# Shift term of the two late-normalised projections: computed from the raw fp32 weights in column-tiled matmuls, with a pooled tile for the shift vector

A Trainium2 kernel in raw Bass, reviewed for correctness before it was run.

## The reference

~~~python
import jax, jax.numpy as jnp
from jax import lax
import numpy as np
D_MODEL = 2048
BATCH = 1
SEQ = 256
DEPTH = 1
CTX_LEN = 256
GRID_W = 64
HEAD_DIM = 128
ATT_W = (3 * D_MODEL) // 4
N_Q_HEADS = ATT_W // HEAD_DIM
N_KV_HEADS = 4
Q_PER_KV = N_Q_HEADS // N_KV_HEADS
KV_W = N_KV_HEADS * HEAD_DIM
FNET_W = D_MODEL // 4
N_FNET_GROUPS = 4
FNET_GROUP = FNET_W // N_FNET_GROUPS
ROPE_THETA = 10000.0
ROPE_AXIS_DIM = HEAD_DIM // 2
ROPE_NFREQ = ROPE_AXIS_DIM // 2
Q_BLOCK = 128
EPS = 1e-6
OFF_Q = 0
OFF_K = OFF_Q + ATT_W
OFF_V = OFF_K + KV_W
OFF_ZA = OFF_V + KV_W
OFF_UB = OFF_ZA + ATT_W
OFF_ZB = OFF_UB + FNET_W
OFF_GA = OFF_ZB + FNET_W
OFF_GB = OFF_GA + D_MODEL
IN_W = OFF_GB + D_MODEL
R_ZA = 0
R_UB = OFF_UB - OFF_ZA
R_ZB = OFF_ZB - OFF_ZA
R_GA = OFF_GA - OFF_ZA
R_GB = OFF_GB - OFF_ZA
def _rmsnorm(x, g):
    xf = x.astype(jnp.float32)
    y = xf * lax.rsqrt(jnp.mean(xf * xf, axis=-1, keepdims=True) + EPS)
    return (y * g.astype(jnp.float32)).astype(x.dtype)
def _modulate(h, shift, scale):
    return h * (1 + scale) + shift
def _heads(p, lo, n_heads):
    b, n, _ = p.shape
    return p[..., lo:lo + n_heads * HEAD_DIM].reshape(b, n, n_heads, HEAD_DIM)
def _axial_rope_tables(n_tokens):
    rows = n_tokens // GRID_W
    row_pos = jnp.repeat(jnp.arange(rows, dtype=jnp.float32), GRID_W)
    col_pos = jnp.tile(jnp.arange(GRID_W, dtype=jnp.float32), rows)
    inv = ROPE_THETA ** (-jnp.arange(ROPE_NFREQ, dtype=jnp.float32) / ROPE_NFREQ)
    ang = jnp.stack([row_pos[:, None] * inv, col_pos[:, None] * inv], axis=1)
    return jnp.cos(ang), jnp.sin(ang)
def _rope(x, cos, sin):
    b, n, h, _ = x.shape
    xf = x.astype(jnp.float32).reshape(b, n, h, 2, 2, ROPE_NFREQ)
    x1, x2 = xf[..., 0, :], xf[..., 1, :]
    cc, ss = cos[None, :, None], sin[None, :, None]
    out = jnp.stack([x1 * cc - x2 * ss, x2 * cc + x1 * ss], axis=-2)
    return out.reshape(b, n, h, HEAD_DIM).astype(x.dtype)
def _attention(q, k, v):
    b, n = q.shape[:2]
    nblk = n // Q_BLOCK
    qb = q.reshape(b, nblk, Q_BLOCK, N_KV_HEADS, Q_PER_KV, HEAD_DIM).transpose(1, 0, 2, 3, 4, 5)
    def block(qi):
        s = jnp.einsum('bqhgd,bkhd->bhgqk', qi, k, preferred_element_type=jnp.float32)
        w = jax.nn.softmax(s, axis=-1).astype(v.dtype)
        return jnp.einsum('bhgqk,bkhd->bqhgd', w, v)
    o = lax.map(block, qb)
    return o.transpose(1, 0, 2, 3, 4, 5).reshape(b, n, ATT_W)
def _fourier_mix(u):
    b, n, _ = u.shape
    ug = u.astype(jnp.float32).reshape(b, n, N_FNET_GROUPS, FNET_GROUP)
    y = jnp.fft.fftn(ug, axes=(1, 3), norm="ortho").real
    return y.reshape(b, n, FNET_W).astype(u.dtype)
def _merge(p_rest, attn, w_pa, w_pb, w_o):
    z_a = p_rest[..., R_ZA:R_UB]
    u_b = p_rest[..., R_UB:R_ZB]
    z_b = p_rest[..., R_ZB:R_GA]
    g_a = jax.nn.sigmoid(p_rest[..., R_GA:R_GB])
    g_b = jax.nn.sigmoid(p_rest[..., R_GB:])
    y_a = (attn * jax.nn.silu(z_a)) @ w_pa
    y_b = (_fourier_mix(u_b) * jax.nn.silu(z_b)) @ w_pb
    return (g_a * y_a + g_b * y_b) @ w_o
def first_inputs(seed: int = 0) -> dict:
    key = jax.random.key(seed)
    ks = jax.random.split(key, 16)
    f32 = jnp.float32
    nrm = lambda k, shape, s: jax.random.normal(k, shape, f32) * s
    return {
        "x": nrm(ks[0], (BATCH, SEQ, D_MODEL), 1.0),
        "c": nrm(ks[1], (BATCH, D_MODEL), 1.0),
        "ctx": nrm(ks[2], (BATCH, CTX_LEN, D_MODEL), 1.0),
        "c_ctx": nrm(ks[3], (D_MODEL,), 1.0),
        "w_ada": nrm(ks[4], (DEPTH, D_MODEL, 3 * D_MODEL), D_MODEL ** -0.5),
        "b_ada": nrm(ks[5], (DEPTH, 3 * D_MODEL), 0.01),
        "norm_g": 1.0 + nrm(ks[6], (DEPTH, D_MODEL), 0.01),
        "w_in": nrm(ks[7], (DEPTH, D_MODEL, IN_W), D_MODEL ** -0.5),
        "q_norm_g": 1.0 + nrm(ks[8], (DEPTH, HEAD_DIM), 0.01),
        "k_norm_g": 1.0 + nrm(ks[9], (DEPTH, HEAD_DIM), 0.01),
        "w_proj_a": nrm(ks[10], (DEPTH, ATT_W, D_MODEL), ATT_W ** -0.5),
        "w_proj_b": nrm(ks[11], (DEPTH, FNET_W, D_MODEL), FNET_W ** -0.5),
        "w_out": nrm(ks[12], (DEPTH, D_MODEL, D_MODEL), D_MODEL ** -0.5),
        "final_g": 1.0 + nrm(ks[13], (D_MODEL,), 0.01),
    }
def first_block(x, c, ctx, c_ctx, w_ada, b_ada, norm_g, w_in, q_norm_g, k_norm_g,
              w_proj_a, w_proj_b, w_out, final_g):
    n_lat = x.shape[1]
    cos, sin = _axial_rope_tables(n_lat)
    q_scale = HEAD_DIM ** -0.5
    silu_c = jax.nn.silu(c)
    silu_cc = jax.nn.silu(c_ctx)
    xs, cs = x, ctx
    for l in range(DEPTH):
        last = l == DEPTH - 1
        w_l = w_in[l]
        shift, scale, gate = jnp.split(silu_c @ w_ada[l] + b_ada[l], 3, axis=-1)
        shift_c, scale_c, gate_c = jnp.split(silu_cc @ w_ada[l] + b_ada[l], 3, axis=-1)
        h = _modulate(_rmsnorm(xs, norm_g[l]), shift[:, None], scale[:, None])
        hc = _modulate(_rmsnorm(cs, norm_g[l]), shift_c, scale_c)
        pc_kv = hc @ w_l[:, OFF_K:OFF_ZA]
        kc = _rmsnorm(_heads(pc_kv, 0, N_KV_HEADS), k_norm_g[l])
        vc = _heads(pc_kv, KV_W, N_KV_HEADS)
        p = h @ w_l
        q = _rope(_rmsnorm(_heads(p, OFF_Q, N_Q_HEADS), q_norm_g[l]), cos, sin) * q_scale
        k = _rope(_rmsnorm(_heads(p, OFF_K, N_KV_HEADS), k_norm_g[l]), cos, sin)
        v = _heads(p, OFF_V, N_KV_HEADS)
        attn = _attention(q, jnp.concatenate([k, kc], axis=1), jnp.concatenate([v, vc], axis=1))
        y = _merge(p[..., OFF_ZA:], attn, w_proj_a[l], w_proj_b[l], w_out[l])
        new_xs = xs + gate[:, None] * y
        if not last:
            qc = _rmsnorm(_heads(hc @ w_l[:, OFF_Q:OFF_K], 0, N_Q_HEADS), q_norm_g[l]) * q_scale
            attn_c = _attention(qc, kc, vc)
            yc = _merge(hc @ w_l[:, OFF_ZA:], attn_c, w_proj_a[l], w_proj_b[l], w_out[l])
            cs = cs + gate_c * yc
        xs = new_xs
    return _rmsnorm(xs, final_g)
SB_HEADS = 16
SB_HEAD_DIM = 128
SB_BLOCK = 128
GDN_HEADS = 16
GDN_K_DIM = 128
GDN_V_DIM = 128
GDN_CONV = 4
GDN_CHUNK = 64
D_FF = -(-8 * D_MODEL // (3 * 256)) * 256
D_SB = SB_HEADS * SB_HEAD_DIM
D_GDN_K = GDN_HEADS * GDN_K_DIM
D_GDN_V = GDN_HEADS * GDN_V_DIM
D_GDN_QKV = 2 * D_GDN_K + D_GDN_V
IN_SPLITS = (D_SB, D_SB, D_SB, D_GDN_QKV, D_GDN_V, GDN_HEADS, GDN_HEADS, D_MODEL, D_MODEL)
IN_OFFSETS = tuple(int(o) for o in np.cumsum(IN_SPLITS)[:-1])
D_IN = int(sum(IN_SPLITS))
def _rms(x, w):
    xf = x.astype(jnp.float32)
    return xf * lax.rsqrt(jnp.mean(xf * xf, axis=-1, keepdims=True) + EPS) * w.astype(jnp.float32)
def _l2norm(x):
    return x * lax.rsqrt(jnp.sum(x * x, axis=-1, keepdims=True) + EPS)
def _heads_2(t, n, d):
    b, s, _ = t.shape
    return t.reshape(b, s, n, d).transpose(0, 2, 1, 3)
def _merge_heads(t):
    b, n, s, d = t.shape
    return t.transpose(0, 2, 1, 3).reshape(b, s, n * d)
def _causal_depthwise_conv(x, w):
    return lax.conv_general_dilated(
        x, w[:, None, :].astype(x.dtype), window_strides=(1,), padding=[(GDN_CONV - 1, 0)],
        dimension_numbers=('NWC', 'WIO', 'NWC'), feature_group_count=x.shape[-1])
def _stick_breaking(q, k, v):
    s_len, d = q.shape[2], q.shape[3]
    scale = d ** -0.5
    outs = []
    for i in range(s_len // SB_BLOCK):
        q0 = i * SB_BLOCK
        kend = q0 + SB_BLOCK
        z = jnp.einsum('bhqd,bhkd->bhqk', q[:, :, q0:kend], k[:, :, :kend]) * scale
        causal = jnp.arange(kend)[None, :] < (q0 + jnp.arange(SB_BLOCK))[:, None]
        log_1m = jnp.where(causal, jax.nn.log_sigmoid(-z), 0.0)
        after = lax.cumsum(log_1m, axis=3, reverse=True) - log_1m
        w = jnp.where(causal, jnp.exp(jax.nn.log_sigmoid(z) + after), 0.0)
        outs.append(jnp.einsum('bhqk,bhkd->bhqd', w, v[:, :, :kend]))
    return jnp.concatenate(outs, axis=2)
def _gated_delta_rule(q, k, v, g, beta):
    b, h, s_len, dk = q.shape
    dv = v.shape[-1]
    n, c = s_len // GDN_CHUNK, GDN_CHUNK
    q = q.reshape(b, h, n, c, dk)
    k = k.reshape(b, h, n, c, dk)
    v = v.reshape(b, h, n, c, dv)
    g = g.reshape(b, h, n, c)
    beta = beta.reshape(b, h, n, c)
    gc = jnp.cumsum(g, axis=-1)
    tril = jnp.tril(jnp.ones((c, c), dtype=bool))
    stril = jnp.tril(jnp.ones((c, c), dtype=bool), k=-1)
    diff = gc[..., :, None] - gc[..., None, :]
    decay = jnp.where(tril, jnp.exp(jnp.where(tril, diff, 0.0)), 0.0)
    kk = jnp.einsum('bhnrd,bhnid->bhnri', k, k)
    m = jnp.eye(c, dtype=q.dtype) + jnp.where(stril, beta[..., :, None] * kk * decay, 0.0)
    solve = lambda rhs: lax.linalg.triangular_solve(m, rhs, left_side=True, lower=True, unit_diagonal=True)
    w_v = solve(beta[..., None] * v)
    w_k = solve((beta * jnp.exp(gc))[..., None] * k)
    attn = jnp.einsum('bhnrd,bhnid->bhnri', q, k) * decay
    q_g = q * jnp.exp(gc)[..., None]
    k_dec = k * jnp.exp(gc[..., -1:] - gc)[..., None]
    g_last = jnp.exp(gc[..., -1])
    def step(state, xs):
        w_v_c, w_k_c, q_g_c, attn_c, k_dec_c, g_last_c = xs
        u = w_v_c - jnp.einsum('bhcd,bhde->bhce', w_k_c, state)
        o = jnp.einsum('bhcd,bhde->bhce', q_g_c, state) + jnp.einsum('bhcj,bhje->bhce', attn_c, u)
        state = g_last_c[..., None, None] * state + jnp.einsum('bhcd,bhce->bhde', k_dec_c, u)
        return state, o
    mv = lambda t: jnp.moveaxis(t, 2, 0)
    state0 = jnp.zeros((b, h, dk, dv), dtype=q.dtype)
    _, o = lax.scan(step, state0, (mv(w_v), mv(w_k), mv(q_g), mv(attn), mv(k_dec), mv(g_last)))
    return jnp.moveaxis(o, 0, 2).reshape(b, h, s_len, dv)
def second_inputs(seed: int = 0) -> dict:
    key = jax.random.key(seed)
    ks = jax.random.split(key, 20)
    f32 = jnp.float32
    nrm = lambda k, shape, s: jax.random.normal(k, shape, f32) * s
    gain = lambda k, shape: 1.0 + 0.02 * jax.random.normal(k, shape, f32)
    dt = jnp.exp(jax.random.uniform(ks[10], (DEPTH, GDN_HEADS), f32, np.log(1e-3), np.log(1e-1)))
    return {
        'x': nrm(ks[0], (BATCH, SEQ, D_MODEL), 1.0),
        'c': nrm(ks[1], (BATCH, D_MODEL), 1.0),
        'w_mod': nrm(ks[2], (DEPTH, D_MODEL, 6 * D_MODEL), 0.5 * D_MODEL ** -0.5),
        'b_mod': nrm(ks[3], (DEPTH, 6 * D_MODEL), 0.02),
        'norm1_w': gain(ks[4], (DEPTH, D_MODEL)),
        'w_in': nrm(ks[5], (DEPTH, D_MODEL, D_IN), D_MODEL ** -0.5),
        'q_norm_w': gain(ks[6], (DEPTH, SB_HEAD_DIM)),
        'k_norm_w': gain(ks[7], (DEPTH, SB_HEAD_DIM)),
        'conv_w': nrm(ks[8], (DEPTH, GDN_CONV, D_GDN_QKV), GDN_CONV ** -0.5),
        'a_log': jnp.log(jax.random.uniform(ks[9], (DEPTH, GDN_HEADS), f32, 1.0, 16.0)),
        'dt_bias': dt + jnp.log(-jnp.expm1(-dt)),
        'o_norm_w': gain(ks[11], (DEPTH, GDN_V_DIM)),
        'p_a': nrm(ks[12], (DEPTH, D_SB, D_MODEL), D_SB ** -0.5),
        'p_b': nrm(ks[13], (DEPTH, D_GDN_V, D_MODEL), D_GDN_V ** -0.5),
        'w_out': nrm(ks[14], (DEPTH, D_MODEL, D_MODEL), D_MODEL ** -0.5),
        'norm2_w': gain(ks[15], (DEPTH, D_MODEL)),
        'w_gate': nrm(ks[16], (DEPTH, D_MODEL, D_FF), D_MODEL ** -0.5),
        'w_up': nrm(ks[17], (DEPTH, D_MODEL, D_FF), D_MODEL ** -0.5),
        'w_down': nrm(ks[18], (DEPTH, D_FF, D_MODEL), D_FF ** -0.5),
    }
def second_block(x, c, w_mod, b_mod, norm1_w, w_in, q_norm_w, k_norm_w, conv_w, a_log, dt_bias,
              o_norm_w, p_a, p_b, w_out, norm2_w, w_gate, w_up, w_down):
    f32 = jnp.float32
    bsz, s_len, _ = x.shape
    h = x.astype(f32)
    c_act = jax.nn.silu(c.astype(f32))
    for l in range(DEPTH):
        mod = c_act @ w_mod[l].astype(f32) + b_mod[l].astype(f32)
        shift1, scale1, gate1, shift2, scale2, gate2 = [t[:, None, :] for t in jnp.split(mod, 6, axis=-1)]
        u = _rms(h, norm1_w[l]) * (1.0 + scale1) + shift1
        proj = u @ w_in[l].astype(f32)
        qa, ka, va, qkv_b, z_b, b_b, a_b, gate_a, gate_b = jnp.split(proj, IN_OFFSETS, axis=-1)
        qa = _rms(_heads_2(qa, SB_HEADS, SB_HEAD_DIM), q_norm_w[l])
        ka = _rms(_heads_2(ka, SB_HEADS, SB_HEAD_DIM), k_norm_w[l])
        va = _heads_2(va, SB_HEADS, SB_HEAD_DIM)
        o_a = _merge_heads(_stick_breaking(qa, ka, va))
        qkv_b = jax.nn.silu(_causal_depthwise_conv(qkv_b, conv_w[l]))
        qb, kb, vb = jnp.split(qkv_b, (D_GDN_K, 2 * D_GDN_K), axis=-1)
        qb = _l2norm(_heads_2(qb, GDN_HEADS, GDN_K_DIM)) * (GDN_K_DIM ** -0.5)
        kb = _l2norm(_heads_2(kb, GDN_HEADS, GDN_K_DIM))
        vb = _heads_2(vb, GDN_HEADS, GDN_V_DIM)
        beta = jax.nn.sigmoid(b_b).transpose(0, 2, 1)
        g = (-jnp.exp(a_log[l].astype(f32)) * jax.nn.softplus(a_b + dt_bias[l].astype(f32))).transpose(0, 2, 1)
        o_b = _gated_delta_rule(qb, kb, vb, g, beta)
        o_b = _rms(o_b, o_norm_w[l]) * jax.nn.silu(_heads_2(z_b, GDN_HEADS, GDN_V_DIM))
        o_b = _merge_heads(o_b)
        merged = (jax.nn.sigmoid(gate_a) * (o_a @ p_a[l].astype(f32))
                  + jax.nn.sigmoid(gate_b) * (o_b @ p_b[l].astype(f32)))
        h = h + gate1 * (merged @ w_out[l].astype(f32))
        u = _rms(h, norm2_w[l]) * (1.0 + scale2) + shift2
        ff = jax.nn.silu(u @ w_gate[l].astype(f32)) * (u @ w_up[l].astype(f32))
        h = h + gate2 * (ff @ w_down[l].astype(f32))
    return h.astype(x.dtype)
def setup_inputs(seed=0):
    out = dict(first_inputs(seed))
    for name, value in second_inputs(seed + 1).items():
        if name != "x":
            out[name + "_2"] = value
    return out
def reference(
    x, c, ctx, c_ctx, w_ada, b_ada, norm_g, w_in, q_norm_g, k_norm_g, w_proj_a, w_proj_b, w_out,
    final_g, c_2, w_mod_2, b_mod_2, norm1_w_2, w_in_2, q_norm_w_2, k_norm_w_2, conv_w_2,
    a_log_2, dt_bias_2, o_norm_w_2, p_a_2, p_b_2, w_out_2, norm2_w_2, w_gate_2, w_up_2,
    w_down_2,
):
    x = first_block(
        x, c, ctx, c_ctx, w_ada, b_ada, norm_g, w_in, q_norm_g, k_norm_g, w_proj_a, w_proj_b,
        w_out, final_g,
    )
    return second_block(
        x, c_2, w_mod_2, b_mod_2, norm1_w_2, w_in_2, q_norm_w_2, k_norm_w_2, conv_w_2, a_log_2,
        dt_bias_2, o_norm_w_2, p_a_2, p_b_2, w_out_2, norm2_w_2, w_gate_2, w_up_2, w_down_2,
    )
_drawn_inputs = setup_inputs
def setup_inputs(seed=0):
    import zlib
    import numpy as np
    out = dict(_drawn_inputs(seed))
    spreads = {}
    factors = {'ctx': 3.473,
     'b_ada': 8.0,
     'norm_g': 8.0,
     'q_norm_g': 8.0,
     'k_norm_g': 8.0,
     'final_g': 5.395,
     'b_mod_2': 2.756,
     'norm1_w_2': 8.0,
     'q_norm_w_2': 26.307,
     'k_norm_w_2': 28.749,
     'o_norm_w_2': 8.0,
     'norm2_w_2': 8.0}
    for name, (base, spread) in spreads.items():
        noise = np.random.default_rng([zlib.crc32(name.encode()), seed]).standard_normal(out[name].shape)
        drawn = base * np.exp(spread * noise) if base else spread * noise
        out[name] = __import__('jax').numpy.asarray(drawn.astype(out[name].dtype))
    for name, factor in factors.items():
        out[name] = (out[name] * factor).astype(out[name].dtype)
    return out
~~~

## The kernel before

This version passed the check below.

Parts that the change does not touch are left out, as marked.

~~~python
import itertools
from collections import deque
from contextlib import ExitStack
import numpy as np
import concourse.bass as bass
from concourse import mybir
ACT = mybir.ActivationFunctionType
ALU = mybir.AluOpType
AX = mybir.AxisListType
F32 = mybir.dt.float32
F32R = mybir.dt.float32r
BF16 = mybir.dt.bfloat16
I32 = mybir.dt.int32
EPS = 1e-6
QS = 128 ** -0.5
NR, NH, NL = 7, 5, 4
HEADS = 5
S_PLACE = [(1, 1), (2, 2)] + [(j, p) for j in range(3, 9) for p in (2, 5)]
KV_FIRST = 7
S_LATE = 2
V_LATE, Z_LATE = 1, 1
R_Q, R_GATE, R_OUT, R_MIX, R_PROJ, R_FF = 1.08, 1.08, 1.0, 0.3, 1.0, 1.0
CALLS = 4
MARGIN = 1.2
FIRST_MARGIN = 0.3
AHEAD = 3
LOADS = 8
GROUPS = [(0, 1), (1, 1)] + [(k, 2) for k in range(2, 16, 2)]
C_C, C_CC, C_C2, C_BADA, C_NG, C_FG, C_BMOD, C_N1, C_N2 = 0, 16, 32, 48, 96, 112, 128, 224, 240
C_QG, C_KG, C_QN, C_KN, C_ON, C_EPS, C_E2, C_SEL, C_CONV = 256, 257, 258, 259, 260, 261, 262, 264, 272
C_E32 = C_CONV + 192
N_COLS = C_E32 + 32
M_SX, M_AX, M_SC, M_AC, M_GATE, M_MOD, M_A1, M_A2, M_ON, M_FG = 0, 1, 2, 3, 4, 5, 11, 12, 13, 14
K_ID, K_ONE, K_CT, K_ST, K_DFT, K_CS = 0, 128, 256, 512, 768, 1792
N_K1 = 2048
# ... lines 36 to 45 left out
class Queue:
    def __init__(self, done, tail):
        self.ops, self.done, self.seen, self.time, self.tail = [], done, {}, 0.0, tail
    def wait(self, tokens):
        self.time = max(self.time, expected(tokens))
        for count, value, _ in tokens:
            if self.seen.get(count, 0) < value:
                self.seen[count] = value
                self.ops.append((count, value))
    def put(self, fn, needs, tell=True, cost=0.1):
        self.wait(needs)
        self.time += cost
        if not tell:
            self.ops.append(fn)
# ... lines 60 to 71 left out
class Store:
    def __init__(self, items, reserve=0):
        self.free = deque((x, []) for x in items)
        self.reserve = reserve
        self.leaving, self.left = [], []
    def take(self):
        while len(self.free) <= self.reserve:
            yield None
        return self.free.popleft()
    def give(self, item, tokens):
        to = self.left if any(item is x for x in self.leaving) else self.free
        to.append((item, tokens))
    def retire(self, items):
        self.leaving = items
        old, self.free = self.free, deque()
        for x in old:
            self.give(*x)
def block_kernel(nc, src, out):
    es = ExitStack()
    sem = lambda name: Count(es.enter_context(nc.semaphore(name)))
    base = 16512
    place = lambda name, shape, dtype, at: nc.alloc_sbuf_tensor_at(name, shape, dtype, offset=base + at)
    at = 0
    RAW = [place(f"raw{i}", [128, 1024], F32, at + 4096 * i) for i in range(NR)]
    at += 4096 * NR
    HI = [place(f"whi{i}", [128, 1024], F32R, at + 4096 * i) for i in range(NH)]
    at += 4096 * NH
    LO = [place(f"wlo{i}", [128, 1024], F32R, at + 4096 * i) for i in range(NL)]
    at += 4096 * NL
    a_h = at
    HL = place("act", [128, 2, 2, 16, 256], F32R, at)
    H, L = HL[:, 0, :, :, :], HL[:, 1, :, :, :]
    at += 65536
    a_c = at
    XC = place("xc", [128, 16, 512], F32, a_c)
    KT = place("k_t", [128, 4, 512], F32, a_c)
    V = place("v_tok", [128, 4, 512], F32, a_c + 8192)
    PB = [place(f"prob{i}", [128, 2, 512], F32, a_c + 16384 + 4096 * i) for i in range(2)]
    PTB = [place(f"prob_t{i}", [128, 4, 256], F32, a_c + 24576 + 4096 * i) for i in range(2)]
    MHL = place("m_act", [128, 2, 16, 256], F32R, a_c)
    MH, ML = MHL[:, 0, :, :], MHL[:, 1, :, :]
    XS = place("xs", [128, 16, 256], F32, a_h + 16384)
    TX2 = [place(f"tx2_{i}", [128, 512], F32, a_c + 2048 * i) for i in range(4)]
    TX = [place(f"tx{i}", [128, 256], F32, a_c + 8192 + 1024 * i) for i in range(8)]
    MA = place("merge_a", [128, 16, 256], F32, a_c)
    OB = place("out_b", [128, 16, 256], F32, a_c + 16384)
    HR = place("h_res", [128, 16, 256], F32, a_c + 16384)
    FHL = place("ff_act", [128, 2, 6, 256], F32R, a_c)
    FH, FL = FHL[:, 0, :, :], FHL[:, 1, :, :]
    at += 32768
    ACC = place("acc", [128, 2048], F32, at)
    CW = place("c_wide", [128, 16, 32], F32, at)
    at += 8192
    a_k = at
    K1 = place("k1", [128, N_K1], F32, a_k)
    K2 = place("k2", [128, N_K2 - 256], F32, a_k + 1024)
    KB = place("kb", [128, 256], BF16, a_k + 1024 + 4 * (N_K2 - 256))
    at += 8192
    COLS = place("cols", [128, N_COLS], F32, at)
    at += 4 * N_COLS
    MOD = place("mod", [128, 16, 16], F32, at)
    at += 1024
    ONER = place("one_r", [128, 128], F32R, at + 384)
    CA = place("c_act", [128, 2, 16], F32, at + 256)
    TRIR = place("tri_r", [128, 128], F32R, at + 384 + 512)
    at += 384 + 1024
    BETA = place("beta", [128, 2, 16], F32, at)
    G = place("g", [128, 2, 16], F32, at + 128)
    GB = place("g_bias", [128, 3, 16], F32, at + 256)
    EA = place("ea", [128, 16], F32, at + 448)
    DTB = place("dtb", [128, 16], F32, at + 512)
    at += 576
    SM = [place(f"small{i}", [128, 8], F32, at + 32 * i) for i in range(32)]
    at += 1024
    SH = place("shift", [128, 16, 2], F32R, at)
    at += 128
    T2 = [place(f"t2_{i}", [128, 512], F32, at + 2048 * i) for i in range(6)]
    T2R = [place(f"t2r_{i}", [128, 512], F32R, at + 2048 * i) for i in range(6)]
    T2R += [place(f"tx2r_{i}", [128, 512], F32R, a_c + 2048 * i) for i in range(4)]
    def rounded(tile):
        return next(r for t, r in zip(T2 + TX2, T2R) if t is tile)
    at += 2048 * 6
    n1 = (229344 - base - at) // 1024
    T1 = [place(f"t1_{i}", [128, 256], F32, at + 1024 * i) for i in range(n1)]
    PS = [es.enter_context(nc.psum_tensor(f"ps{i}", [128, 512], F32)) for i in range(8)]
    spill = src["spill"]
    scratch = src["scratch"]
    PE, AC, DV, GP, SP = (Queue(sem(n), tail) for n, tail in
                          (("pe", 0.22), ("act", 0.12), ("dve", 0.12), ("pool", 0.02), ("sp", 0.1)))
    raw_in = [sem(f"raw_in{i}") for i in range(NR)]
    banks = Store(PS)
    t1 = Store(T1)
    t2 = Store(T2)
    small = Store(SM)
    pstore, ptstore = Store(PB), Store(PTB)
    swaps = Store([sem(f"swap{i}") for i in range(4)])
    ident = K1[:, K_ID:K_ID + 128]
    ones = K1[:, K_ONE:K_ONE + 128]
    one = K1[:, K_ONE:K_ONE + 1]
    col = lambda i, n=1: COLS[:, i:i + n]
    eps = col(C_EPS)
    def k2(i, n=128):
        return K2[:, i - 256:i - 256 + n]
    def size(x):
        n = 1
        for d in x.shape[1:]:
            n *= d
        return n
    psum = lambda x: isinstance(x.tensor, bass.PSumTensorHandle)
    column = lambda x: x is not None and not isinstance(x, float)
    table = ["tanh"]
    def ln_table():
        if table[0] != "ln":
            table[0] = "ln"
            AC.put(lambda e: e.preload_act_table_set("natural_log_exp_and_others"), [], tell=False, cost=1.28)
    def act(o, i, func, needs, scale=1.0, bias=None, accum=None):
        kw = {"scale": scale}
        load = 0.0
        if func == ACT.Ln:
            ln_table()
        elif func == ACT.Tanh and table[0] != "tanh":
            table[0], load = "tanh", 1.29
        if bias is not None:
            kw["bias"] = bias
        if accum is not None:
            kw["accum_out"] = accum
        cost = load + (0.05 if psum(i) else 0.11) + size(o) / 1210 + 0.09 * (column(scale) + column(bias) + (accum is not None))
        return AC.put(lambda e: e.activation(o, i, func, **kw), needs, cost=cost)
    def copy(o, i, needs, scale=1.0):
        return act(o, i, ACT.Copy, needs, scale=scale)
    def copy_v(o, i, needs):
        return DV.put(lambda e: e.tensor_copy(o, i), needs, cost=0.07 + size(o) * (0.00104 if psum(i) else 0.00052))
    def tt(o, a, b, op, needs, q=None):
        return (q or DV).put(lambda e: e.tensor_tensor(o, a, b, op), needs, cost=max(0.4, size(o) * 0.0036) if q else 0.07 + size(o) * 0.00104)
    def ts(o, a, s1, op0, needs, s2=None, op1=None, q=None):
        cost = 0.4 if q else (0.07 + 0.06 * column(s1) + size(o) * (0.00104 if psum(a) else 0.00052))
        if op1 is None:
            return (q or DV).put(lambda e: e.tensor_scalar(o, a, s1, None, op0), needs, cost=cost)
        return (q or DV).put(lambda e: e.tensor_scalar(o, a, s1, s2, op0, op1), needs, cost=cost)
    def stt(o, a, s, b, op0, op1, needs, accum=None):
        kw = {} if accum is None else {"accum_out": accum}
        return DV.put(lambda e: e.scalar_tensor_tensor(o, a, s, b, op0, op1, **kw), needs,
                      cost=0.07 + size(o) * 0.00104 + 0.06 * column(s))
    def mm(o, w, x, start, stop, needs=(), tell=False, cost=None):
        cost = cost or 2 * max(0.107, size(o) / 1200) if x.dtype == F32 else cost or size(o) / 2265 + 0.005
        return PE.put(lambda e: e.matmul(o, w, x, start=start, stop=stop), needs, tell, cost)
    def flip(o, i, needs=(), tell=False):
        return PE.put(lambda e: e.transpose(o, i, ident), needs, tell, 0.109)
    def flip_blocks(o, i, needs):
        return DV.put(lambda e: e.transpose(o, i), needs, cost=0.1 + size(o) * 0.00104)
    def dma(o, i, count, needs=(), q=None):
        q = q or SP
# ... lines 224 to 226 left out
        return count.add(16, q.time + 2.0)
    def lo_part(o, full, hi, needs):
        return tt(o, full, hi.bitcast(F32), ALU.subtract, needs)
    spare = [FIRST_MARGIN]
    def hop(tokens):
        if expected(tokens) > PE.time + 0.05:
            yield [(c, v, when - spare[0]) for c, v, when in tokens]
    def split(kt, s, full, needs, scale=1.0):
# ... lines 235 to 238 left out
        if scale == 1.0:
            u = lo_part(l, full, h, needs + t)
        else:
            u = stt(l, full, scale, h.bitcast(F32), ALU.mult, ALU.subtract, needs + t)
        return t + u
    def mm_hi(u, w, rhs, first, needs):
# ... lines 245 to 248 left out
        else:
            mm(both(u.bank[:, :]), w, x, first, False, needs)
    def mm_lo(u, w, rhs, last, needs, tell):
        o = u.out if u.width == 512 else u.bank[:, 256:512]
        return mm(o, w, rhs[1], False, last, needs, tell=tell)
    def join(bank, tok):
        x, f = yield from t1.take()
# ... lines 256 to 262 left out
    U, W = pair(0), pair(1)
# ... lines 264 to 314 left out
    def grab_bank():
        n = 0
        while not banks.free:
            rest()
            n += 1
            assert n < 900, "no bank"
        return banks.free.popleft()
    banks.reserve = 1
    stream = []
    ring = {"hi": 0, "raw": 0}
    class Unit:
        def __init__(self, width, rhs, after, gate=None):
# ... lines 327 to 333 left out
    def gemm(name, weights, pieces, rhs, after, width=256, kt0=0, gate=None):
        u = Unit(width, rhs, after, gate)
        k = 0
        n = sum(pieces)
        for p in pieces:
            add({"kind": "G", "src": weights(k, p), "cols": 128 * p, "unit": u,
                 "kts": list(range(k, k + p)), "last": n - 1, "kt0": kt0})
            k += p
        return u
    pe_free = {}
    raw_free = {}
    def issue(i):
        it = stream[i]
        if it["kind"] in "GSBM":
            r = ring["raw"]
            ring["raw"] += 1
            it["raw"] = r
            s = r % NR
            needs = raw_free[r - NR] if r >= NR else []
            dst = RAW[s][:, 0:it["cols"]]
            if "shape" in it:
                dst = dst.rearrange("p (a b) -> p a b", a=it["shape"])
            it["in"] = dma(dst, it["src"], raw_in[s], needs)
        elif it["kind"] == "L":
            it["run"]()
    def prepare(i):
        it = stream[i]
        kind = it["kind"]
        if kind in "GB":
            n = ring["hi"]
            ring["hi"] += 1
            it["n"] = n
            c = it["cols"]
            raw = RAW[it["raw"] % NR][:, 0:c]
            hi, lo = HI[n % NH][:, 0:c], LO[n % NL][:, 0:c]
            t = copy(hi, raw, it["in"] + (pe_free["hi", n - NH] if n >= NH else []))
            u = lo_part(lo, raw, hi, it["in"] + t + (pe_free["lo", n - NL] if n >= NL else []))
            it["hi"], it["lo"] = t, u
            raw_free[it["raw"]] = t + u
        elif kind == "M":
            kt, half = it["kt"], it["half"]
            raw = RAW[it["raw"] % NR][:, 0:1024]
            a = ACC[:, 1024 * half:1024 * half + 1024]
            w = CA[:, it["vec"], kt:kt + 1]
            key = ("acc", half)
            if kt == 0:
                t = ts(a, raw, w, ALU.mult, it["in"] + state.get(key, []) + state["c_act"])
            else:
                t = stt(a, raw, w, a, ALU.mult, ALU.add, it["in"] + state[key])
            state[key] = t
            raw_free[it["raw"]] = t
    state = {"start": True}
    def piece(it):
        kind = it["kind"]
        if kind == "G":
            run_gemm(it)
        elif kind == "X":
            it["run"]()
        elif kind in "SBF":
            it["pe"](it)
        if kind in "GSBF":
            step()
    def ready(rhs, kt):
        n = 0
        while True:
            x = rhs(kt)
            if x[1] is not None:
                return x
            rest()
            n += 1
            assert n < 2000, "operand is never queued"
    def run_gemm(it):
        u = it["unit"]
        n = it["n"]
        hi, lo = HI[n % NH], LO[n % NL]
        if u.bank is None:
            n_ = 0
            while u.gate and not u.gate():
                rest()
                n_ += 1
                assert n_ < 2000, "gate stays shut"
            u.bank, free = grab_bank()
            PE.wait(free)
        PE.wait(it["hi"])
        count = 0
        for j, kt in enumerate(it["kts"]):
            x, needs = ready(u.rhs, it["kt0"] + kt)
            mm_hi(u, hi[:, 128 * j:128 * j + 128], x, kt == 0, needs)
            count += 2
            if count >= CALLS:
                step()
                count = 0
        last = None
        for j, kt in enumerate(it["kts"]):
            x, needs = u.rhs(it["kt0"] + kt)
            w = lo[:, 128 * j:128 * j + 128]
            end = j == len(it["kts"]) - 1
            last = mm_lo(u, w, x, kt == it["last"], it["lo"], end)
            count += 1
            if count >= CALLS and not end:
                step()
                count = 0
        pe_free[("hi", n)] = pe_free[("lo", n)] = last
        if it["kts"][-1] == it["last"]:
            u.after(u.bank, last)
    def together(units, weights, **more):
        units = [Unit(*u) for u in units]
        out = []
        for k in range(0, 16, 4):
            out.append([{"kind": "B", "src": weights(i, 2, slice(128 * k, 128 * k + 512)), "shape": 2, "cols": 1024,
                         "pe": run_group, "units": units[i:i + 2], "kts": range(k, k + 4), **more}
                        for i in range(0, len(units), 2)])
        return out
    def run_group(it):
        n = it["n"]
        hi, lo = HI[n % NH], LO[n % NL]
        last = None
        at = 0
        for u in it["units"]:
            if it["kts"][0] == 0:
                u.bank, free = grab_bank()
                PE.wait(free)
            for kt in it["kts"]:
                x, needs = ready(u.rhs, kt)
                w = slice(at, at + 128)
                mm_hi(u, hi[:, w], x, kt == 0, needs + it["hi"])
                if "late" in it:
                    mm_shift(it["late"], it["units"].index(u), kt, hi[:, w], lo[:, w], it["lo"])
                last = mm_lo(u, lo[:, w], x, kt == 15, it["lo"], kt == it["kts"][-1])
                at += 128
                if kt != it["kts"][-1]:
                    step()
            if kt == 15:
                u.after(u.bank, last)
            step()
        pe_free[("hi", n)] = pe_free[("lo", n)] = last
        if "late" in it:
            for kt in it["kts"]:
                state["used", it["late"], kt] = last
            if kt == 15:
                start(shift_sums(it["late"], last))
    def mm_shift(name, i, kt, hi, lo, needs):
        if kt == 0 and i == 0:
            while ("shift", name) not in state:
                rest()
            state["sums", name], free = grab_bank()
            PE.wait(free + state["shift", name])
        o = state["sums", name][:, 2 * i:2 * i + 2]
        mm(o, hi, SH[:, kt, :], kt == 0 and i == 0, False, cost=0.06)
        mm(o, lo, SH[:, kt, :], False, kt == 15 and i == 1, needs, cost=0.06)
    def shift_sums(name, tok):
        sm, f = yield from small.take()
        yield from hop(tok + f)
        bank = state["sums", name]
        k = copy_v(sm[:, 0:4], bank[:, 0:4], tok + f)
        banks.give(bank, k)
        state["offset", name] = sm, tt(sm[:, 4:6], sm[:, 0:4:2], sm[:, 1:4:2], ALU.add, k)
    def join_late(name, i, bank, tok):
        x, a = yield from join(bank, tok)
        while ("root", name) not in state or ("offset", name) not in state:
            yield None
        r, k = state["root", name]
        sm, t = state["offset", name]
        yield from hop(a + k)
        a = tt(x[:, :], x[:, :], r, ALU.mult, a + k)
        yield from hop(a + t)
        a = act(x[:, :], x[:, :], ACT.Identity, a + t, bias=sm[:, 4 + i:5 + i])
        state["fixed", name] = state.get(("fixed", name), []) + [a]
        if len(state["fixed", name]) == 2:
            small.give(sm, a)
        return x, a
    def scaled(name, pair, n, x, slot, needs, free):
        while ("scale", name) not in state:
            yield None
        needs = needs + state["scale", name] + free
        a = MOD[:, slot, n:n + 1]
        yield from hop(needs)
        h = copy(pair[0](n), x, needs, scale=a)
        yield from hop(h)
        l = stt(pair[1](n), x, a, pair[0](n).bitcast(F32), ALU.mult, ALU.subtract, h)
        operand["raw " + name, n] = h + l
    def hasty(i, k):
        return state["start"] and k > max(i, 0) + 1 and stream[k]["kind"] == "B"
    def early(it):
        if it["kind"] == "B":
            return expected(it["in"]) <= PE.time and (ring["hi"] < NL or ("lo", ring["hi"] - NL) in pe_free)
        return it["kind"] == "S"
    def flow():
        n = len(stream)
        at = after = 0
        for i in range(-LOADS, n):
            while at <= min(i + LOADS, n - 1):
                if stream[at]["kind"] in "GSBM" and ring["raw"] >= NR and ring["raw"] - NR not in raw_free:
                    break
                issue(at)
                at += 1
            first = i >= 0 and stream[i]["kind"] == "X"
            if first:
                piece(stream[i])
            while after < n and (after <= i + AHEAD and not hasty(i, after) or after < at and early(stream[after])):
                prepare(after)
                after += 1
            if i >= 0 and not first:
                piece(stream[i])
        stream.clear()
# ... lines 539 to 542 left out
    def act_c():
        cols = state["cols"]
        big, _ = t1.free.popleft()
        toks = []
        zero = GP.put(lambda e: e.memset(CW[:, :, :], 0.0), [], cost=0.6)
        for i, c in enumerate((C_C, C_CC, C_C2)):
            t = act(big[:, 16 * i:16 * i + 16], col(c, 16), ACT.Tanh, cols, scale=0.5)
            t = stt(big[:, 64 + 16 * i:80 + 16 * i], big[:, 16 * i:16 * i + 16], 1.0, col(c, 16), ALU.add, ALU.mult, t)
            f = big[:, 128 + 16 * i:144 + 16 * i]
            t = ts(f, big[:, 64 + 16 * i:80 + 16 * i], 0.5, ALU.mult, t)
# ... lines 553 to 557 left out
        state["c_act"] = toks
        t = tt(MOD[:, M_FG, :], col(C_FG, 16), col(C_FG, 16), ALU.mult, cols)
        ts(MOD[:, M_FG, :], MOD[:, M_FG, :], EPS, ALU.add, t)
        t1.give(big, toks)
    def s_pe(it):
        sec, j, kts = it["sec"], it["j"], it["kts"]
        c = 128 * GROUPS[j][1]
        if kts[0] == 0 and sec == 0:
            state["s_bank"], free = grab_bank()
            PE.wait(free + state["c_act"])
        bank = state["s_bank"]
        w = RAW[it["raw"] % NR]
        PE.wait(it["in"])
        for k, kt in enumerate(kts):
            q = kt % 4
            last = mm(bank[32 * q:32 * q + 32, c * sec:c * sec + c], CW[:, kt, :], w[:, c * k:c * k + c], kt < 4, kt >= 12,
                      tell=kt == kts[-1], cost=c / 2330)
        raw_free[it["raw"]] = state["acc", 0] = last
        if kts[-1] == 15 and sec == 1:
            start(s_cols(j, bank, last))
    def s_cols(j, bank, tok):
        k, n = GROUPS[j]
        rows, f = yield from t2.take()
        yield from hop(tok + f)
        t = copy(rows[:, 0:256 * n], bank[:, 0:256 * n], tok + f)
        yield t
        PE.wait(t)
        for sec in range(2):
            for b in range(n):
                x = n * sec + b
                last = mm(bank[:, 2 * x:2 * x + 2], rows[:, 128 * x:128 * x + 128], col(C_SEL, 2), True, True,
                          tell=sec == 1 and b == n - 1)
        t2.give(rows, last)
        yield from hop(last)
        toks = []
        for sec in range(2):
            for s in range(2):
                bias = col(C_BADA + 16 * (1 - sec) + k, n)
                i = bank[:, 2 * n * sec:2 * n * sec + 2 * n].rearrange("p (b s) -> p s b", s=2)[:, s, :]
                o = MOD[:, (M_AX, M_SX)[sec] + 2 * s, k:k + n]
                t = tt(o, i, bias, ALU.add, last)
                toks += t
                if sec == 0:
                    toks += stt(o, o, 1.0, col(C_NG + k, n), ALU.add, ALU.mult, t)
        banks.give(bank, toks)
        state["mod", j] = toks
        yield from h_group(j)
    def squares():
        bank, f = yield from banks.take()
        PE.wait(f + state["k1"])
        for kt in range(16):
# ... lines 609 to 614 left out
            q = kt % 4
            t = mm(bank[32 * q:32 * q + 32, :], ones[:, 0:32], sq[:, :], kt < 4, kt >= 12, t, tell=True, cost=0.22)
            t2.give(sq, t)
        state["squares"] = bank, t
# ... lines 619 to 739 left out
    gate_tile = {}
    def silu_job(key, bank, tok, late=None):
        x, a = yield from (join_late(*late, bank, tok) if late else join(bank, tok))
        w, f = yield from t1.take()
# ... lines 744 to 890 left out
    def rhs_m(kt):
        return halves(MHL[:, :, kt, :]), operand.get(("m", kt))
    def rhs_p(kt):
        return halves(HL[:, :, 1, kt, :]), operand.get(("w", kt))
    def add_scaled(o, bank, g, x, needs):
        t = stt(o, bank[:, 256:512], g, x, ALU.mult, ALU.add, needs)
        return stt(o, bank[:, 0:256], g, o, ALU.mult, ALU.add, t)
    def out1_job(n, bank, tok):
        x = XS[:, n, :]
        t = add_scaled(x, bank, MOD[:, M_GATE, n:n + 1], x, tok + state["xs_in"] + state["sec", M_GATE])
        banks.give(bank, t)
        sq, f = yield from t2.take()
        if n < 15:
            yield from hop(t)
        a = act(sq[:, 0:256], x, ACT.Square, t + f)
        b = copy(sq[:, 256:512], sq[:, 0:256], a, scale=MOD[:, M_FG, n:n + 1])
        if n == 0:
            state["sum"], f = yield from t2.take()
            k = copy_v(state["sum"][:, :], sq[:, :], a + b + f)
        elif n < 15:
            while ("sum", n - 1) not in state:
# ... lines 912 to 921 left out
    def boundary1():
# ... lines 923 to 937 left out
        yield from hop(tn + fy + fv)
        k = act(y[:, m2], bank[:, m2], ACT.Ln, tn + fy, scale=1.0 / 2048, bias=col(C_E2))
        j = ts(v[:, m2], bank[:, m2], 1.0 / 2048, ALU.mult, k + fv, EPS * EPS, ALU.add)
        banks.give(bank, j)
# ... lines 942 to 944 left out
        banks.give(other, k)
        yield from operands(U, "u", XS, M_A1, M_MOD, y[:, m2], r2 + state["scale", "u"] + state["sec", M_MOD])
        r1 = yield from rsqrt_apart(y[:, m1], v[:, m1], w[:, m1], k)
        t2.give(v, r1)
        t2.give(w, r1)
        yield from x2_job(y, r1, operand["u", 15])
    def operands(pair, name, x, a, b, r, needs):
        made = {}
        for n in range(18):
            if n < 16:
                u, f = yield from t1.take()
                made[n] = u, stt(u[:, :], x[:, n, :], MOD[:, a, n:n + 1], r, ALU.mult, ALU.mult, needs + f)
            if 0 < n < 17:
                u, t = made[n - 1]
                while ("used", name, n - 1) not in state:
                    yield None
                yield from hop(t)
                h = act(pair[0](n - 1), u[:, :], ACT.Identity, t + state["used", name, n - 1], bias=MOD[:, b, n - 1:n])
                made[n - 1] = u, h
            if n > 1:
                k = n - 2
                u, h = made[k]
                l = stt(pair[1](k), u[:, :], MOD[:, b, k:k + 1], pair[0](k).bitcast(F32), ALU.add, ALU.subtract, h)
                t1.give(u, l)
                operand[name, k] = h + l
                yield None
    def x2_job(y, r1, last):
        toks = last
        for n in range(16):
            x = XS[:, n, :]
            toks = stt(x, x, col(C_FG + n), y[:, 0:256], ALU.mult, ALU.mult, r1 + last)
            if n % 2:
                yield None
        while len(state.get(("fixed", "u"), [])) < 2:
            yield None
        t2.give(y, toks + sum(state["fixed", "u"], []))
        state["spilled"] = dma(spill, XS[:, :, :], l_spill, toks)
    def m_sum(it):
        key = ("acc", it["half"])
        a = ACC[:, 1024 * it["half"]:1024 * it["half"] + 1024].rearrange("p (j q i) -> p j q i", q=4, i=32)
        bank, f = grab_bank()
        PE.wait(f + state[key])
        for q in range(4):
            o = bank[32 * q:32 * q + 32, 0:256].rearrange("p (j i) -> p j i", i=32)
            t = mm(o, ones[:, 0:32], a[:, :, q, :], True, True, tell=q == 3, cost=0.11)
        state[key] = t
        start(m_keep(it["slot"], 8 * it["half"], it["bias"], bank, t))
    def m_keep(slot, at, bias, bank, t):
        d, f = yield from t1.take()
        yield from hop(t + f)
        done = []
        for j in range(8):
            done += stt(d[:, 32 * j:32 * j + 32], bank[:, 32 * j:32 * j + 32], 1.0, col(C_E32, 32), ALU.mult, ALU.mult,
                        t + f, accum=MOD[:, slot, at + j:at + j + 1])
        banks.give(bank, done)
        t1.give(d, done)
        o = MOD[:, slot, at:at + 8]
        state["sec", slot] = state.get(("sec", slot), []) + tt(o, o, col(bias + at, 8), ALU.add, done)
        state["halves", slot] = state.get(("halves", slot), 0) + 1
        if state["halves", slot] == 2:
            yield state["sec", slot]
            section(slot, state["sec", slot])
    def section(slot, needs):
        if slot == M_MOD + 1:
            a1 = MOD[:, M_A1, :]
            j = stt(a1, MOD[:, slot, :], 1.0, col(C_N1, 16), ALU.add, ALU.mult, needs)
            state["scale", "u"] = tt(a1, a1, col(C_FG, 16), ALU.mult, j)
        elif slot == M_MOD + 4:
            state["scale", "u2"] = stt(MOD[:, M_A2, :], MOD[:, slot, :], 1.0, col(C_N2, 16), ALU.add, ALU.mult, needs)
        elif slot in (M_MOD, M_MOD + 3):
            h = copy(SH[:, :, 0], MOD[:, slot, :], needs + state.get(("used", "u", 15), []))
            l = lo_part(SH[:, :, 1], MOD[:, slot, :], SH[:, :, 0], h)
            state["shift", "u" if slot == M_MOD else "u2"] = h + l
    def m_items():
        secs = [(M_GATE, 0, C_BADA + 32, lambda kt, h: src["w_ada"][128 * kt:128 * kt + 128, 1024 * h:1024 + 1024 * h])]
        for s in (1, 0, 2, 4, 3, 5):
            secs.append((M_MOD + s, 1, C_BMOD + 16 * s,
                         lambda kt, h, s=s: src["w_mod"][128 * kt:128 * kt + 128, 2048 * s + 1024 * h:2048 * s + 1024 * h + 1024]))
        for slot, vec, bias, w in secs:
            for kt in range(16):
                for half in range(2):
                    yield {"kind": "M", "src": w(kt, half), "cols": 1024, "vec": vec, "kt": kt, "half": half}
            for half in range(2):
                yield {"kind": "F", "pe": m_sum, "slot": slot, "half": half, "bias": bias}
    m_next = m_items()
    m_credit = [0.0]
    def ms(rate):
        m_credit[0] += rate
        while m_credit[0] >= 1:
            m_credit[0] -= 1
            it = next(m_next, None)
            if it:
                add(it)
    w1 = src["w1"]
    tile1 = lambda n: lambda k, p: w1[n, :, 128 * k:128 * k + 128 * p]
    def load_first():
        state["k1"] = dma(K1[:, 0:256], src["k1"][:, 0:256], l_k1)
        state["xc"] = [dma(XC[:, 4 * i:4 * i + 4, :], src["xc"][:, 4 * i:4 * i + 4, :], l_xc[i]) for i in range(4)]
        state["one_r"] = copy(ONER[:, :], ones, state["k1"])
    def load_k1():
        state["k1"] = dma(K1[:, 256:], src["k1"][:, 256:], l_k1)
    first_loads()
    load_first()
    act_c()
    start(squares())
    settle()
    start(norm_in())
    def s_group(j):
        return [{"kind": "S", "src": src["w_s"][i], "cols": 1024, "pe": s_pe, "sec": sec, "j": j, "kts": range(kt, kt + m)}
                for i, (j_, sec, kt, m) in enumerate(_s_tiles()) if j_ == j]
    units = [Unit(512, rhs_both, lambda b, t, i=i: start((k_job if i < 4 else v_job)(i % 4, b, t))) for i in range(KV_FIRST)]
    k_group_pieces = deque({"kind": "B", "src": src["w_kv"][i, :, 0:128 * m * n], "cols": 128 * m * n, "pe": run_group,
                            "units": units[u:u + m], "kts": range(k, k + n)} for i, (u, m, k, n) in enumerate(_kv_tiles()))
    landed = deque()
    def run_landed():
        landed.popleft()()
    def load_piece():
        it = k_group_pieces.popleft()
        landed.append(lambda: run_group(it))
        add({**it, "pe": lambda new: it.update(new)})
    s_tiles = [(x, (j, i) in S_PLACE) for j in range(len(GROUPS)) for i, x in enumerate(s_group(j))]
    for n, (x, loads) in enumerate(s_tiles):
        add(x)
        if loads:
            load_piece()
        if n >= S_LATE and s_tiles[n - S_LATE][1]:
            add({"kind": "X", "run": run_landed})
    while k_group_pieces:
# ... lines 1073 to 1076 left out
    HALVES = (8, 8)
# ... lines 1078 to 1138 left out
    def more_tiles():
        free = PE.mark()
        for x in TX:
            t1.give(x, free)
        for x in TX2:
            t2.give(x, free)
    def sb_q(h, bank, tok):
        x, a = yield from (join(bank, tok) if h else join_late("u", 0, bank, tok))
# ... lines 1147 to 1256 left out
    def ba_pe(it):
        n = it["n"]
        hi, lo = HI[n % NH], LO[n % NL]
        bank, f = grab_bank()
        PE.wait(f + it["hi"] + it["lo"])
        o = bank[0:32, 0:256]
        for kt in range(16):
# ... lines 1264 to 1314 left out
    def conv_job(h, x, bank, tok):
# ... lines 1316 to 1347 left out
        else:
            k = stt(y[:, :], th[:, :], 1.0, y[:, :], ALU.add, ALU.mult, a)
            t1.give(th, k)
            gate_tile["v", h] = y, k
    def both(x):
        return x.rearrange("p (a t) -> p a t", a=2)
    def two(x):
# ... lines 1355 to 1401 left out
    def gdn_main(h):
# ... lines 1403 to 1424 left out
        b2, f2 = yield from banks.take()
        PE.wait(f + f2 + kin)
        mm(ba[:, :], kq[:, 0:128], kq[:, :], True, True, tell=True)
        kq2 = both(kq[:, :])[:, :, 128:256]
# ... lines 1429 to 1737 left out
    LEAD = 5
# ... lines 1739 to 1754 left out
    LEAD = 6
# ... lines 1756 to 1825 left out
def _constants():
# ... lines 1827 to 1831 left out
    pos = np.stack([np.repeat(np.arange(4.0), 64), np.tile(np.arange(64.0), 4)])
# ... lines 1833 to 1854 left out
def _lay_out(x):
# ... lines 1856 to 1896 left out
    cols[:, C_E32:C_E32 + 32] = np.tile(np.eye(32), (4, 1))
# ... lines 1898 to 1901 left out
def kernel(**inputs):
# ... lines 1903 to 1907 left out
    src = {k: nc.dram_tensor("in_" + k, v.shape, F32, kind="ExternalInput").ap() for k, v in arrays.items()}
    src["spill"] = nc.dram_tensor("spill", (128, 16, 256), F32).ap()
    src["scratch"] = nc.dram_tensor("scratch", (16, 256), F32).ap()
    out = nc.dram_tensor("out_0_dram", (2048, 256), F32, kind="ExternalOutput").ap()
# ... lines 1912 to 1915 left out
~~~

## The change

The projections that start before the norm is known need a separate product of the modulation shift with the weights. This version makes the shift the stationary operand: a 32-column block per k-tile, with the shift in column 0 and zeros elsewhere. The raw fp32 weights stream past it, four k-tiles into the four 32-partition strips of one bank, and a small selector matmul folds the strips and turns the row into a per-channel column. This replaces many two-column matmuls on split weights, and the fixed `shift` buffer gives way to a tile borrowed from `t2`.

~~~diff
--- before.py
+++ after.py
@@ -142,10 +142,8 @@
     DTB = place("dtb", [128, 16], F32, at + 512)
     at += 576
     SM = [place(f"small{i}", [128, 8], F32, at + 32 * i) for i in range(32)]
     at += 1024
-    SH = place("shift", [128, 16, 2], F32R, at)
-    at += 128
     T2 = [place(f"t2_{i}", [128, 512], F32, at + 2048 * i) for i in range(6)]
     T2R = [place(f"t2r_{i}", [128, 512], F32R, at + 2048 * i) for i in range(6)]
     T2R += [place(f"tx2r_{i}", [128, 512], F32R, a_c + 2048 * i) for i in range(4)]
     def rounded(tile):
@@ -368,9 +366,10 @@
             hi, lo = HI[n % NH][:, 0:c], LO[n % NL][:, 0:c]
             t = copy(hi, raw, it["in"] + (pe_free["hi", n - NH] if n >= NH else []))
             u = lo_part(lo, raw, hi, it["in"] + t + (pe_free["lo", n - NL] if n >= NL else []))
             it["hi"], it["lo"] = t, u
-            raw_free[it["raw"]] = t + u
+            if "late" not in it:
+                raw_free[it["raw"]] = t + u
         elif kind == "M":
             kt, half = it["kt"], it["half"]
             raw = RAW[it["raw"] % NR][:, 0:1024]
             a = ACC[:, 1024 * half:1024 * half + 1024]
@@ -448,18 +447,18 @@
         n = it["n"]
         hi, lo = HI[n % NH], LO[n % NL]
         last = None
         at = 0
+        if "late" in it:
+            mm_shift(it)
         for u in it["units"]:
             if it["kts"][0] == 0:
                 u.bank, free = grab_bank()
                 PE.wait(free)
             for kt in it["kts"]:
                 x, needs = ready(u.rhs, kt)
                 w = slice(at, at + 128)
                 mm_hi(u, hi[:, w], x, kt == 0, needs + it["hi"])
-                if "late" in it:
-                    mm_shift(it["late"], it["units"].index(u), kt, hi[:, w], lo[:, w], it["lo"])
                 last = mm_lo(u, lo[:, w], x, kt == 15, it["lo"], kt == it["kts"][-1])
                 at += 128
                 if kt != it["kts"][-1]:
                     step()
@@ -469,26 +468,41 @@
         pe_free[("hi", n)] = pe_free[("lo", n)] = last
         if "late" in it:
             for kt in it["kts"]:
                 state["used", it["late"], kt] = last
-            if kt == 15:
-                start(shift_sums(it["late"], last))
-    def mm_shift(name, i, kt, hi, lo, needs):
-        if kt == 0 and i == 0:
+    def mm_shift(it):
+        name, kts = it["late"], it["kts"]
+        if kts[0] == 0:
             while ("shift", name) not in state:
                 rest()
             state["sums", name], free = grab_bank()
-            PE.wait(free + state["shift", name])
-        o = state["sums", name][:, 2 * i:2 * i + 2]
-        mm(o, hi, SH[:, kt, :], kt == 0 and i == 0, False, cost=0.06)
-        mm(o, lo, SH[:, kt, :], False, kt == 15 and i == 1, needs, cost=0.06)
+            PE.wait(free + state["shift", name][1])
+        bank = state["sums", name]
+        tile = state["shift", name][0]
+        sh = tile[:, :].rearrange("p (k s) -> p k s", k=16)
+        w = RAW[it["raw"] % NR][:, :].rearrange("p (u k c) -> p u k c", u=2, k=4)
+        PE.wait(it["in"])
+        for k, kt in enumerate(kts):
+            last = mm(both(bank[32 * k:32 * k + 32, 0:256]), sh[:, kt, :], w[:, :, k, :], kt < 4, kt >= 12, tell=k == 3, cost=0.11)
+        raw_free[it["raw"]] = it["hi"] + it["lo"] + last
+        if kts[-1] == 15:
+            t2.give(tile, last)
+            start(shift_sums(name, last))
     def shift_sums(name, tok):
-        sm, f = yield from small.take()
-        yield from hop(tok + f)
+        rows, f = yield from t1.take()
+        sm, f2 = yield from small.take()
+        yield from hop(tok + f + f2)
         bank = state["sums", name]
-        k = copy_v(sm[:, 0:4], bank[:, 0:4], tok + f)
+        k = copy_v(rows[:, :], bank[:, 0:256], tok + f)
+        yield k
+        PE.wait(k)
+        for i in range(2):
+            t = mm(bank[:, 2 * i:2 * i + 2], rows[:, 128 * i:128 * i + 128], col(C_SEL, 2), True, True, tell=i == 1)
+        t1.give(rows, t)
+        yield from hop(t)
+        k = copy_v(sm[:, 4:6], bank[:, 0:4:2], t + f2)
         banks.give(bank, k)
-        state["offset", name] = sm, tt(sm[:, 4:6], sm[:, 0:4:2], sm[:, 1:4:2], ALU.add, k)
+        state["offset", name] = sm, k
     def join_late(name, i, bank, tok):
         x, a = yield from join(bank, tok)
         while ("root", name) not in state or ("offset", name) not in state:
             yield None
@@ -1002,20 +1016,23 @@
         state["sec", slot] = state.get(("sec", slot), []) + tt(o, o, col(bias + at, 8), ALU.add, done)
         state["halves", slot] = state.get(("halves", slot), 0) + 1
         if state["halves", slot] == 2:
             yield state["sec", slot]
-            section(slot, state["sec", slot])
+            yield from section(slot, state["sec", slot])
     def section(slot, needs):
         if slot == M_MOD + 1:
             a1 = MOD[:, M_A1, :]
             j = stt(a1, MOD[:, slot, :], 1.0, col(C_N1, 16), ALU.add, ALU.mult, needs)
             state["scale", "u"] = tt(a1, a1, col(C_FG, 16), ALU.mult, j)
         elif slot == M_MOD + 4:
             state["scale", "u2"] = stt(MOD[:, M_A2, :], MOD[:, slot, :], 1.0, col(C_N2, 16), ALU.add, ALU.mult, needs)
         elif slot in (M_MOD, M_MOD + 3):
-            h = copy(SH[:, :, 0], MOD[:, slot, :], needs + state.get(("used", "u", 15), []))
-            l = lo_part(SH[:, :, 1], MOD[:, slot, :], SH[:, :, 0], h)
-            state["shift", "u" if slot == M_MOD else "u2"] = h + l
+            tile, f = yield from t2.take()
+            yield from hop(needs + f)
+            sh = tile[:, :].rearrange("p (k s) -> p k s", k=16)
+            for i in range(2):
+                h = copy(sh[:, 8 * i:8 * i + 8, :], K1[:, 0:256].rearrange("p (k s) -> p k s", k=8), needs + f, scale=0.0)
+            state["shift", "u" if slot == M_MOD else "u2"] = tile, copy(sh[:, :, 0], MOD[:, slot, :], h)
     def m_items():
         secs = [(M_GATE, 0, C_BADA + 32, lambda kt, h: src["w_ada"][128 * kt:128 * kt + 128, 1024 * h:1024 + 1024 * h])]
         for s in (1, 0, 2, 4, 3, 5):
             secs.append((M_MOD + s, 1, C_BMOD + 16 * s,
~~~

## The check

The check is the build for the chip, then a run in the instruction-level simulator with its race detector on. The run must end, and the outputs must be finite and agree with the reference within bounds. The ways it can end:

A. it passes
B. a data race: two accesses to the same memory (SBUF, PSUM or DRAM) that nothing orders, a PSUM bank conflict among them
C. a semaphore race: a wait that different increments can meet, or an increment or clear that is not ordered with a wait and can change what the wait sees
D. deadlock or hang: instructions wait on each other for ever, whether the build finds the cycle, the simulator stops, or the run times out
E. NaN or inf turns up in an output or on the way
F. wrong values: finite, but they differ from the reference by more than the check allows
G. a read of memory that was never written or still holds another tile's data, or an access out of bounds
H. the build refuses the kernel: no space, an operand or instruction that the hardware rules do not allow, or a check of the builder such as low-precision accumulation
I. the chip stops the program with an error

## The review, before the run

**Weight layout.** `run_group` walks units, then `kts`, in steps of 128 columns. A column is therefore `512*u + 128*k + c`, which is what `"p (u k c) -> p u k c", u=2, k=4` reads. Moving operand `[128, 2, 128]` and output `both(bank[32k:32k+32, 0:256])` match. Strided 3-D fp32 operands already occur in `m_sum`.

**PSUM accumulation.** Each strip `k` receives kt = k, k+4, k+8, k+12, with `start` at kt<4 and `stop` at kt>=12. The Trainium skill's PSUM page says a first matmul clears bits per bank and quadrant, so the four open groups do not disturb each other. `s_pe` uses the same pattern. All 128 partitions of columns 0:256 are written before `copy_v(rows[:, :], bank[:, 0:256], ...)`.

**Fold.** Only row 32q of each strip is non-zero. `C_SEL` gives the pair (sum, 0) per unit, and `bank[:, 0:4:2]` takes columns 0 and 2 into `sm[:, 4:6]`, which `join_late` reads as `4 + i`. `PE.wait(k)` orders PE's overwrite of the bank after DVE's read. The last copy waits for `t`, and the bank is given back with `k`.

**Shift tile.** Two ACT copies with `scale=0.0` zero 8*32 columns each, together all 512. Their source `K1[:, 0:256]` is finite, is never overlaid (`K2` starts 1024 bytes on), and was already waited for by ACT in the `ONER` copy. The copy into column 0 waits for the second zero copy. ACT's counter is cumulative, so the first is covered too. PE waits for `state["shift", name][1]`, and `t2.give(tile, last)` follows the last reader.

**RAW slots.** PE now reads RAW after `PE.wait(it["in"])`. The slot is released with `it["hi"] + it["lo"] + last`, so the next DMA into it, and its semaphore increment, wait for all three readers. Late release could leave `prepare` with an item not yet issued. With NR = 7, item i+3 needs only a slot four items back, already run, so `at` stays ahead of `i + AHEAD`. `S` items already free their slots this late.

**Generator change.** `section` now yields, and its visible caller uses `yield from`. Slots with no yield still run their body.

**Space.** Removing 128 bytes takes the remainder from 14176 to 14304 bytes, so `n1` stays 13.

**Least trusted: `t2` occupancy.** `while ("shift", name) not in state: rest()` has no bound, and `section` must now obtain a `t2` tile. At the first boundary the visible holders are `sum`, then `y`, `v`, `w`, of which the last three persist through `operands`. With the shift tile those three make four of six, and transient `sq` tiles come back without the late group. `shift_sums` also needs one of 13 `t1` tiles, and it is started before the last late units call `after`.

The second shift tile is held until the feed-forward group. If it were one of `TX2`, whose bytes are later `MA`, retiring that region would stall or overlap. Slot `M_MOD + 3` ends at item 204 of 238. If `ms` is called about once per weight tile, block one yields roughly 65*1.08 + 32 = 102 items. The mix phase at 0.3 then adds roughly 34 to 67, so 204 falls well into the projection phase, after `TX2` should have left. The old code also needed this section to follow the first late group, since both shared `SH`. The `ms` calls and the retire point are in omitted lines, so this stays an estimate.

**Numerics.** The shift term is now a plain fp32 product, no worse than the split one.

Chances: A 80, B 3, C 1, D 7, E 1, F 4, G 2, H 2, I 0.

Forecast: A

## The result

The version passed the check. It also gave the right result on a Trainium2 chip.

## Which parts matter

Each of these was run through the same check:

- the change without its part at lines 146 to 147 (from `SH = place("shift", [128, 16, 2], F32R, at)`) of the kernel before: passed the check
- the change without its part at lines 372 to 372 (from `raw_free[it["raw"]] = t + u`) of the kernel before: failed with a data race ("RaceCondition: Single-core race (core 0) / WRITE(raw1_50) without proper synchronization with prior op READ(raw1_50) which is PE instruction #4054, but this WRITE is only synchronized with PE instructions through #4005. The current op is SDMA packets on HWDGE queue of SP (qSPDynamicHW) engines 0,1,2,3,4,5,6,7,8,9,10,11,12,13,14,15 (#433 on engine 0). / Prior Instruction I-4877 :  PE Matmult wait:S[raw_in1]>=896 out=[dt.float32@ps4_set:[[512, 32], [1, 256]]] in=[dt.float32@raw1_50_set:[[1024, 128], [512, 2], [1, 128]], dt.float32@t2_3_141_set:[[512, 128],")

## Why

**The raw weight slot (decided by a run).** A late group's slot in `RAW` now has three readers: ACT (`copy` into `hi`), DVE (`lo_part`) and PE (`mm_shift`). ACT and DVE are queued in `prepare`, up to `AHEAD` = 3 items or more before PE reaches the item. `if "late" not in it:` therefore withholds `raw_free` at that point. `mm_shift` sets it afterwards with `raw_free[it["raw"]] = it["hi"] + it["lo"] + last`.

While the entry is missing, `issue` cannot reuse the slot, because `flow` breaks on `ring["raw"] - NR not in raw_free`. With the old unconditional line put back, the check failed with a data race. A DMA's write of `raw1_50` was not ordered after the read by PE Matmult #4054: the DMA was synchronised with PE only through #4005. The later assignment in `mm_shift` could not help, since a DMA already issued had taken the early tokens.

The other direction is held by `PE.wait(it["in"])`; the same message shows the matmul waiting on `S[raw_in1]>=896`. `last` alone would not cover ACT and DVE, because `mm_shift` waits for the load and not for `hi` or `lo`. Dropping those tokens was not run.

**The late release does not starve `prepare`.** At trip i, `prepare` normally needs item i+3. If every item in between takes a slot, that load reuses the slot of item i-4, whose piece has run. Items without a raw load only push the predecessor further back.

**The four strips in one bank.** `kt < 4` starts and `kt >= 12` stops one group per 32-partition strip. The Trainium skill's PSUM page says a first matmul clears written bits for the bank in the quadrants it writes, so four open groups at equal columns are independent. Two groups open at once in one strip, each with its own start, would break this (not run). The sums then pass PE, DVE copy, PE selector, DVE copy, with `tok`, `PE.wait(k)` and the tokens `t` ordering the three hand-overs, and `banks.give(bank, k)` comes last.

**The shift tile.** `sh` is zeroed by two ACT copies with `scale=0.0` of `K1[:, 0:256]`, which cover 2 × 8 × 32 = 512 columns. Column 0 is written after `h`, the second of them. PE waits for that write through `state["shift", name][1]`, and `t2.give(tile, last)` follows the final reader. The two groups no longer share a fixed buffer, and the pool's tokens order any reuse of a tile, so the old `("used", "u", 15)` dependency is not needed.

**Index order.** The view `(u k c)` of the raw tile matches the walk `at += 128` over units, then `kts`. The selector's rows are filled in left-out lines; the passing result shows that column 0 of each block agrees with them.

**The removed buffer.** Keeping `SH` also passed. The remainder is 14176 bytes with it and 14304 without, and both give 13 `t1` tiles. The removal is tidying, not a condition for correctness.

**Not settled.** The pass shows that `section` always got its `t2` tile, not how close the pool came to empty. In the failing run the tile read by #4054 was `t2_3`, one of the six permanent tiles; the message does not say which late group that was. How near the second shift tile came to the `TX2` region is unknown.

## On a chip

A simulator pass leaves open whether the chip's per-quadrant written bits and PSUM bank collisions behave as modelled where four accumulation groups share a bank and DVE then reads it. The skill's PSUM page measures those bits per quadrant and column, and the code separates PE from DVE by semaphores. This version also gave the right result on a Trainium2 chip.

## The review in hindsight

The forecast was right. The deciding step was "PE now reads RAW after `PE.wait(it["in"])`. The slot is released with `it["hi"] + it["lo"] + last`", followed by the check that later release cannot starve `prepare`. The run with the old release line put back shows that the kernel races if the slot is also declared free in `prepare`.

One omission is in the paragraph on the `RAW` slots. It does not say what the conditional in `prepare` prevents: `issue` taking the early tokens before `mm_shift` is reached. The code for that was printed, in the break inside `flow` and in `needs = raw_free[r - NR] if r >= NR else []`.

The item count for the second shift tile rested on an assumed `ms` rate, which the review itself called an estimate. The space count, 13 tiles either way, agrees with the run that kept `SH`.

## What to carry to other kernels

When a change gives a buffer a new reader on another engine, find where the buffer is declared free and check that the release covers every reader, by its own token or by one that waited for it. Check also that the release is not recorded before the new reader is queued, since a load already issued keeps the tokens it was given; here the early record alone produced a data race. When a release moves later, count the slots against the look-ahead to see whether the stage that needs the next load can starve.
